# A change to a kernel

A Trainium2 kernel in raw Bass for eight cores. Each change is traced through the code before it is run; then its result is given, and at the end why.

## The inputs

From the reference program:

~~~python
D_MODEL = 2048
BATCH = 4
SEQ = 2048
DEPTH = 1
DEC_BATCH = 128
DEC_SEQ = 1
N_META = 16
D_SSD = D_MODEL
SSD_HEADDIM = 64
SSD_HEADS = D_SSD // SSD_HEADDIM
SSD_GROUPS = 4
SSD_STATE = 128
SSD_CONV = 4
D_SC = D_MODEL
SC_CONV = 3
CHUNK = 128
EPS = 1e-5
D_GN = SSD_GROUPS * SSD_STATE
D_XBC = D_SSD + 2 * D_GN
D_MIX = D_SSD + D_SC
SPLITS = (D_SSD, D_SSD + D_XBC, D_SSD + D_XBC + SSD_HEADS,
          D_SSD + D_XBC + SSD_HEADS + D_SC, D_SSD + D_XBC + SSD_HEADS + 2 * D_SC,
          D_SSD + D_XBC + SSD_HEADS + 3 * D_SC)
D_IN_PROJ = D_SSD + D_XBC + SSD_HEADS + 4 * D_SC
def setup_inputs(seed: int = 0) -> dict:
    key = jax.random.key(seed)
    ks = jax.random.split(key, 20)
    f32 = jnp.float32
    x_prompt = jax.random.normal(ks[0], (BATCH, SEQ, D_MODEL), f32)
    x_sample = jax.random.normal(ks[1], (DEC_BATCH, DEC_SEQ, D_MODEL), f32)
    state_ssm = 0.1 * jax.random.normal(ks[2], (DEPTH, DEC_BATCH, SSD_HEADS, SSD_HEADDIM, SSD_STATE), f32)
    state_ssd_conv = jax.random.normal(ks[3], (DEPTH, DEC_BATCH, SSD_CONV - 1, D_XBC), f32)
    state_short_conv = jax.random.normal(ks[4], (DEPTH, DEC_BATCH, SC_CONV - 1, D_SC), f32)
    meta_tokens = jax.random.normal(ks[5], (N_META, D_MODEL), f32)
    norm_w = 1.0 + 0.02 * jax.random.normal(ks[6], (DEPTH, D_MODEL), f32)
    w_in = jax.random.normal(ks[7], (DEPTH, D_MODEL, D_IN_PROJ), f32) * D_MODEL ** -0.5
    conv_ssd_w = jax.random.normal(ks[8], (DEPTH, SSD_CONV, D_XBC), f32) * SSD_CONV ** -0.5
    conv_ssd_b = 0.02 * jax.random.normal(ks[9], (DEPTH, D_XBC), f32)
    dt0 = jnp.exp(jax.random.uniform(ks[10], (DEPTH, SSD_HEADS), f32) * (math.log(0.1) - math.log(0.001)) + math.log(0.001))
    dt_bias = dt0 + jnp.log(-jnp.expm1(-dt0))
    a_log = jnp.log(jax.random.uniform(ks[11], (DEPTH, SSD_HEADS), f32, 1.0, 16.0))
    d_skip = 1.0 + 0.1 * jax.random.normal(ks[12], (DEPTH, SSD_HEADS), f32)
    ssd_norm_w = 1.0 + 0.02 * jax.random.normal(ks[13], (DEPTH, D_SSD), f32)
    conv_sc_w = jax.random.normal(ks[14], (DEPTH, SC_CONV, D_SC), f32) * SC_CONV ** -0.5
    sc_norm_w = 1.0 + 0.02 * jax.random.normal(ks[15], (DEPTH, D_SC), f32)
    w_out = jax.random.normal(ks[16], (DEPTH, D_MIX, D_MODEL), f32) * D_MIX ** -0.5
    final_norm_w = 1.0 + 0.02 * jax.random.normal(ks[17], (D_MODEL,), f32)
    return {"x_prompt": x_prompt, "x_sample": x_sample, "state_ssm": state_ssm,
            "state_ssd_conv": state_ssd_conv, "state_short_conv": state_short_conv,
            "meta_tokens": meta_tokens, "norm_w": norm_w, "w_in": w_in, "conv_ssd_w": conv_ssd_w,
            "conv_ssd_b": conv_ssd_b, "dt_bias": dt_bias, "a_log": a_log, "d_skip": d_skip,
            "ssd_norm_w": ssd_norm_w, "conv_sc_w": conv_sc_w, "sc_norm_w": sc_norm_w,
            "w_out": w_out, "final_norm_w": final_norm_w}
~~~

## The kernel

This version passes the check below. Parts that the changes do not touch are left out, as marked.

~~~python
import numpy as np
from contextlib import ExitStack
import concourse.bass as bass
import concourse.mybir as mybir
from concourse.bass_utils import run_bass_kernel_spmd
F32 = mybir.dt.float32
BF16 = mybir.dt.bfloat16
AF = mybir.ActivationFunctionType
ALU = mybir.AluOpType
AX = mybir.AxisListType
D = 2048
NE = 1056
HALO0, OWN0 = 16, 32
# ... lines 14 to 17 left out
HALVES = [(32, 544), (544, 1056)]
# ... lines 19 to 23 left out
        self.value, self.after = 0, {}
# ... lines 25 to 27 left out
        self.after[key] = self.value
# ... lines 29 to 32 left out
        self.after[key] = self.value
        return self.handle, 16
    def at(self, *key):
        return self.handle, (self.known[self.name][key] if self.known else 1)
# ... lines 37 to 52 left out
        for (c0, c1) in spans:
# ... lines 54 to 60 left out
def build(known=None):
# ... lines 62 to 88 left out
    JOBS, BLOCKS, OF_JOB, BANK_BEFORE, SLOT, SLOT_BEFORE = jobs_and_blocks()
    JP, JX, JZ, JS = 0, 20, 44, 60
# ... lines 91 to 93 left out
    with ExitStack() as es:
        E = es.enter_context
        def sig(name):
            s = Sig(E(nc.semaphore(name)), name, known)
            sigs[name] = s
            return s
        def sb(name, shape, dt):
            return E(nc.sbuf_tensor("s_" + name, shape, dt))
# ... lines 102 to 107 left out
        d_scr, d_copy, d_fin = sig("d_scr"), sig("d_copy"), sig("d_fin")
        d_rows = [sig("d_rows%d" % b) for b in range(2)]
        d_wout = [sig("d_wout%d" % b) for b in range(2)]
        d_res = [sig("d_res%d" % b) for b in range(9)]
        d_y = sig("d_y")
        bar = sig("bar")
# ... lines 114 to 119 stand in the diff
        pe_buf, act_buf, dve_buf = sig("pe_buf"), sig("act_buf"), sig("dve_buf")
        pe_rows, act_rows = sig("pe_rows"), sig("act_rows")
        pe_ssd, act_ssd, dve_ssd, pool_ssd = sig("pe_ssd"), sig("act_ssd"), sig("dve_ssd"), sig("pool_ssd")
        pe_smp, act_smp, dve_smp = sig("pe_smp"), sig("act_smp"), sig("dve_smp")
        pe_sum, act_sq = sig("pe_sum"), sig("act_sq")
# ... lines 125 to 136 left out
        post_t = sb("post", [128, 24, NE], BF16)
        post = [post_t[:, ct, :] for ct in range(24)]
# ... lines 139 to 142 left out
        gi = sb("gi", [128, 16896], BF16)
        gbc = gi[:, 0:4096].bitcast(F32)
        hnb = [gi[:, 12288 + 2048 * b:14336 + 2048 * b] for b in range(2)]
# ... lines 146 to 156 stand in the diff
        Sb = sb("Sb", [128, 2048], BF16)
        hnTP = post_t[:, 8:24, :]
        St = [post_t[:, 16 + 4 * k:20 + 4 * k, :].rearrange("p a b -> p (a b)").bitcast(F32)[:, 0:2048]
              .rearrange("p (j n) -> p j n", j=16) for k in range(2)]
        cm = sb("cm", [128, 512], F32)
# ... lines 162 to 171 stand in the diff
        dtb_bc, alog_bc = hvec[:, 0:32], hvec[:, 32:64]
        a_bc = sb("a_bc", [128, 32], F32)
        wdt = sb("wdt", [128, 16, 32], BF16)
        dtP = sb("dtP", [128, 8, 32], F32)
        dtaP = sb("dtaP", [128, 8, 32], F32)
        dtO, dtaO = dtP, dtaP
# ... lines 178 to 185 stand in the diff
        svraw = sb("svraw", [128, 16, 16, 3], F32)
        svacc = sb("svacc", [128, 48], F32)
        tsb = sb("tsb", [128, 16, 16], F32)
        xlastP = sb("xlastP", [128, 24, 3], F32)
# ... lines 190 to 196 stand in the diff
        rs16 = sb("rs16", [128, 2, 16], F32)
        smp_f = sb("smp_f", [128, 2048], F32)
        xin = [gi[:, 4096 + 4096 * b:8192 + 4096 * b].bitcast(F32) for b in range(2)] + [Sf, smp_f]
        BtokP = smp_f[:].bitcast(BF16).rearrange("p (c n) -> p c n", c=8)
        xddP = [post[4 + b][:, 0:1024] for b in range(2)]
        sxp = smp_f[:, 0:384].rearrange("p (a b) -> p a b", a=24)
        decx, dtx, xdts, ysT = [smp_f[:, 384 + 256 * i:640 + 256 * i].rearrange("p (a b) -> p a b", a=16) for i in range(4)]
        yg_s = smp_f[:, 1408:1920].rearrange("p (q a b) -> p q a b", q=2, a=16)
        sacc = smp_f[:, 1920:2048].rearrange("p (a b) -> p a b", a=2)
        ps = E(nc.psum_tensor("ps", [128, 4096], F32))
# ... lines 207 to 215 left out
        def bank(i):
# ... lines 217 to 226 stand in the diff
            return cvec[:, 96 + ct:97 + ct]
# ... lines 228 to 299 left out
        def dt_pe(e, batch):
            src, tok0 = (hnTP, 0) if batch == "P" else (hnT, OWN0)
# ... lines 302 to 312 left out
        def dt_dve_sum(e, batch):
            e.wait_ge(*pe_dt.at(batch))
            e.wait_ge(*dve_init.at("a"))
            for n, (R, dt, dta, sums) in enumerate(dt_places(batch)):
                w = sums.shape[1]
                e.tensor_tensor(out=dt[0:R], in0=sums, in1=dtb_bc[0:R, :].unsqueeze(1).to_broadcast([R, w, 32]), op=ALU.add).then_inc(*dve_dt("sum", batch, n))
        def dt_act(e, batch):
            places = dt_places(batch)
            for n, (R, dt, dta, sums) in enumerate(places):
                e.wait_ge(*dve_dt.at("sum", batch, n))
                e.activation(out=dt[0:R], in_=dt[0:R], func=AF.Exp).then_inc(*act_dt("exp", batch, n))
            for n, (R, dt, dta, sums) in enumerate(places):
                e.wait_ge(*act_dt.at("exp", batch, n))
                e.activation(out=dt[0:R], in_=dt[0:R], func=AF.Ln, bias=1.0).then_inc(*act_dt("ln", batch, n))
        def dt_dve(e, batch):
            for n, (R, dt, dta, sums) in enumerate(dt_places(batch)):
                w = sums.shape[1]
                e.wait_ge(*act_dt.at("ln", batch, n))
                if batch == "P":
# ... lines 332 to 344 stand in the diff
                e.wait_ge(*pe_mm.at(OF_JOB[SLOT_BEFORE[j]][-1]))
            e.dma_start(out=Wp[:, 2048 * s:2048 * (s + 1)], in_=w_cols[col_tile(col)]).then_inc(*d_w[s].dma(j))
        def proj_steps_pe(e, n):
            j, kind, c0, c1, bk = BLOCKS[n]
            s, src = SLOT[j], (hnTP if kind == "P" else hnT)
# ... lines 350 to 378 left out
        def conv_evict_act(e, j, n):
            _, kind, c0, c1, bk = BLOCKS[n]
            rb, ct = j % 2, JOBS[j][1]
# ... lines 382 to 387 left out
        def conv_tap_act(e, j):
            ct, rb = JOBS[j][1], j % 2
# ... lines 390 to 460 left out
        def btok_act(e, j):
            e.wait_ge(*pe_pre.at("turned", j))
            e.copy(out=BtokP[:, :, 128 * j:128 * (j + 1)], in_=turned).then_inc(*act_pre("btok", j))
# ... lines 464 to 481 left out
        def first_act(e, j):
            ct = JOBS[j][1]
            e.wait_ge(*pe_pre.at("state", j))
            e.copy(out=Sf[:, 128 * ct:128 * (ct + 1)], in_=bank(5)[:, 0:128]).then_inc(*act_pre("first", j))
            if j == JX - 1:
                e.wait_ge(*act_pre.at("first", j))
                e.copy(out=Sb[:], in_=Sf[:]).then_inc(*act_pre("sb"))
        BUFS = [("x", scv[:, i, 1536 * h:1536 * (h + 1)], 12, i, h) for i in range(3) for h in range(2)]
        BUFS += [("v", ssc[:, i, :], 16, i, 0) for i in range(2)]
        def buffers_sp(e, r):
            kind, src, n, i, h = BUFS[r]
# ... lines 493 to 496 left out
            e.dma_start(out=xin[r % 2][0:16, 0:128 * n], in_=src).then_inc(*d_xin[r % 2].dma("buf", r))
# ... lines 498 to 500 left out
        def buffers_pe(e, r):
            kind, src, n, i, h = BUFS[r]
            pv = bank(7)[:, 0:16 * n].rearrange("p (j t) -> p j t", j=n)
            e.wait_ge(*d_xin[r % 2].at("buf", r))
# ... lines 505 to 511 stand in the diff
        def buffers_act(e, r):
            kind, src, n, i, h = BUFS[r]
            pv = bank(7)[:, 0:16 * n].rearrange("p (j t) -> p j t", j=n)
            e.wait_ge(*pe_buf.at(r))
            if kind == "x":
                e.copy(out=sraw[:, 12 * h:12 * (h + 1), :, i], in_=pv).then_inc(*act_buf(r))
            else:
# ... lines 519 to 661 stand in the diff
            if i < 7:
                e.wait_ge(*dve_ssd.at("add", i, 3))
                e.copy(out=Sb[:], in_=Sf[:]).then_inc(*act_ssd("sb", i))
            yield
        def ssd_mt_dve(e, i, g):
            c0 = chunk(i)[0]
            ab = g % 2
            e.wait_ge(*act_ssd.at("dec", i, g, 1))
# ... lines 670 to 729 stand in the diff
            for q in range(4):
                if q >= 2:
                    e.wait_ge(*act_ssd.at("fin", q - 2))
                for j in range(4 * q, 4 * q + 4):
                    ins = e.transpose(out=bank(5 + q % 2)[:, 128 * (j % 4):128 * (j % 4 + 1)], in_=Sf[:, 128 * j:128 * (j + 1)], identity=identf)
                ins.then_inc(*pe_ssd("fin", q))
        def fin_act(e):
            for q in range(4):
                e.wait_ge(*pe_ssd.at("fin", q))
                e.copy(out=stgf[:, 512 * q:512 * (q + 1)], in_=bank(5 + q % 2)).then_inc(*act_ssd("fin", q))
# ... lines 740 to 779 stand in the diff
            k = b % 2
# ... lines 781 to 786 left out
            e.dma_start(out=Bc[k], in_=scr[b:b + 1, :].to_broadcast([128, 1024])).then_inc(*d_bc[k].dma(b))
        def bctok_sp(e):
            e.wait_ge(*act_smp.at("bc", 1))
            e.dma_start(out=scr, in_=bctok[0:16, :]).then_inc(*d_scr.dma())
            e.wait_ge(*d_scr.at())
        def smp_sp(e):
            e.wait_ge(*dve_ssd.at("add", 7, 3))
# ... lines 794 to 822 left out
        def z_copy_act(e, n):
            j, kind, c0, c1, bk = BLOCKS[n]
# ... lines 825 to 838 left out
        def zn_act(e, k):
            if 0 <= k < 32:
                half, i = k // 16, k % 16
                c0, c1 = HALVES[half]
# ... lines 843 to 849 left out
        def zn_pe(e, k):
            if 0 <= k < 32:
                half, i = k // 16, k % 16
# ... lines 853 to 856 left out
        def zn_dve(e, k):
            if k in (15, 31):
                half = k // 16
                c0, c1 = 512 * half, 512 * (half + 1)
                e.wait_ge(*pe_zn.at(k))
                e.tensor_scalar(out=rstz[:, c0:c1], in0=bank(7), scalar1=1.0 / D, scalar2=EPS, op0=ALU.mult, op1=ALU.add).then_inc(*dve_zn("mean", half))
# ... lines 863 to 865 left out
            elif 38 <= k < 54:
                i = k - 38
                e.wait_ge(*dve_zn.at("rstd"))
                e.scalar_tensor_tensor(out=post[i][:, OWN0:NE], in0=post[i][:, OWN0:NE], scalar=cvec[:, 120 + i:121 + i],
                                       in1=rstz, op0=ALU.mult, op1=ALU.mult).then_inc(*dve_zn("tile", i))
        def sc_square_act(e, f):
            for half, (c0, c1) in enumerate(HALVES):
# ... lines 873 to 885 stand in the diff
                e.activation(out=acc[1][:, c0:c1], in_=acc[1][:, c0:c1], func=AF.Sqrt).then_inc(*act_norm("root", half))
        def sc_norm_dve(e):
            e.wait_ge(*dve_gate.at("sc", OF_JOB[JS + 63][2]))
            for half, (c0, c1) in enumerate(HALVES):
                e.wait_ge(*pe_sum.at(15, half))
                e.tensor_scalar(out=acc[1][:, c0:c1], in0=bank(5 + half), scalar1=1.0 / D, scalar2=EPS, op0=ALU.mult, op1=ALU.add).then_inc(*dve_norm("mean", half))
            for half, (c0, c1) in enumerate(HALVES):
                e.wait_ge(*act_norm.at("root", half))
                e.reciprocal(out=acc[1][:, c0:c1], in_=acc[1][:, c0:c1]).then_inc(*dve_norm("rstd", half))
        def sc_norm_tile_dve(e, f):
            if f == 0:
                e.wait_ge(*dve_norm.at("rstd", 1))
            e.scalar_tensor_tensor(out=ysc[f][:, OWN0:NE], in0=ysc[f][:, OWN0:NE], scalar=cvec[:, 184 + f:185 + f],
                                   in1=acc[1][:, OWN0:NE], op0=ALU.mult, op1=ALU.mult).then_inc(*dve_norm("tile", f))
        def c_act(e, j, n):
            _, kind, c0, c1, bk = BLOCKS[n]
# ... lines 902 to 909 left out
        def h_dve(e, j, n):
            _, kind, c0, c1, bk = BLOCKS[n]
# ... lines 912 to 1113 left out
            e.tensor_tensor(out=oa, in0=oa, in1=bank(n % 6)[0:R, 0:width], op=ALU.add).then_inc(*dve_out("sum", p, ti))
# ... lines 1115 to 1147 left out
        def tensor_program(e):
# ... lines 1149 to 1160 left out
            for j in range(2, JZ):
# ... lines 1162 to 1165 left out
                if j <= JX + 1:
                    turn_pe(e, j - 2)
                if 7 <= j <= JX + 2:
                    state_pe(e, j - 3)
                if 2 <= j <= 18 and j % 2 == 0:
# ... lines 1171 to 1181 stand in the diff
                        next(gate, None)
            fin_pe(e)
            for j in range(JS, JS + 64):
                for b, n in enumerate(OF_JOB[j]):
# ... lines 1186 to 1195 left out
        def scalar_program(e):
            e.wait_ge(*d_cm.at())
            e.copy(out=identb[:], in_=identf).then_inc(*act_init("consts"))
            for t in range(8):
                hn_act(e, t)
                if t:
                    hn_act_out(e, t - 1)
# ... lines 1203 to 1212 stand in the diff
                        dt_act(e, "P")
                    conv_evict_act(e, j, OF_JOB[j][1])
# ... lines 1215 to 1217 left out
                conv_tap_act(e, j)
                if j == 3:
# ... lines 1220 to 1246 stand in the diff
                    z_silu_act(e, 2 * i + 1)
# ... lines 1248 to 1276 left out
        def vector_program(e):
# ... lines 1278 to 1289 left out
            for j in range(JP, JZ):
# ... lines 1291 to 1296 left out
                if j == 26:
# ... lines 1298 to 1303 stand in the diff
            sconv_dve(e)
# ... lines 1305 to 1401 left out
    triL = np.triu(np.ones((128, 128), np.float32))
    triU = np.tril(np.ones((128, 128), np.float32), -1)
# ... lines 1404 to 1438 left out
        b, half = c // 2, c % 2
# ... lines 1440 to 1465 left out
        b, half = c // 2, c % 2
# ... lines 1467 to 1478 left out
~~~

## The check

Each version is built for the chip and then run in the instruction-level simulator with its race detector on. The run must end, and the outputs must be finite and agree with the reference within bounds. A version can fail by a data race, a semaphore race, a deadlock, NaN or inf, wrong values, a read of memory that it has not written, or a refusal by the build. The simulator fills memory that was never written with NaN and refuses most reads of bytes that still belong to an earlier tile.

## Change 1, to the kernel above

~~~diff
--- before.py
+++ after.py
@@ -114,6 +114,7 @@
         act_init, dve_init = sig("act_init"), sig("dve_init")
         act_hn, dve_hn, pe_tr = sig("act_hn"), sig("dve_hn"), sig("pe_tr")
         act_dt, dve_dt, pe_dt = sig("act_dt"), sig("dve_dt"), sig("pe_dt")
+        pe_sums, act_sums, dve_sums = sig("pe_sums"), sig("act_sums"), sig("dve_sums")
         pe_mm, act_ev, dve_ev = sig("pe_mm"), sig("act_ev"), sig("dve_ev")
         act_conv, dve_conv = sig("act_conv"), sig("dve_conv")
         pe_pre, act_pre, dve_pre = sig("pe_pre"), sig("act_pre"), sig("dve_pre")
@@ -146,11 +147,12 @@
         decT = [gi[:, 4160 + 1024 * b:5184 + 1024 * b].rearrange("p (r l) -> p r l", r=8) for b in range(2)]
         MT = [gi[:, 6208 + 1024 * b:7232 + 1024 * b].rearrange("p (r l) -> p r l", r=8) for b in range(2)]
         CTe = [gi[:, 512 * b:512 * (b + 1)].rearrange("p (r l) -> p r l", r=4) for b in range(4)]
-        CBm = gi[:, 9216:9728].rearrange("p (g l) -> p g l", g=4)
-        xdt = gi[:, 9728:11776]
-        xdd = gi[:, 11776:13824]
-        Btok = gi[:, 13824:14336]
-        zraw = [gi[:, 14336:16448].bitcast(F32), gi[:, 2048:4160].bitcast(F32)]
+        Eb = [gi[:, 8256 + 512 * b:8768 + 512 * b].rearrange("p (r l) -> p r l", r=4) for b in range(2)]
+        CBm = gi[:, 9280:9792].rearrange("p (g l) -> p g l", g=4)
+        xdt = gi[:, 9792:11840]
+        xdd = gi[:, 11840:13888]
+        Btok = gi[:, 13888:14400]
+        zraw = [gi[:, 14400:16512].bitcast(F32), gi[:, 2048:4160].bitcast(F32)]
         ysc_t = gi[:, 0:16896].rearrange("p (f t) -> p f t", f=16)
         ysc = [ysc_t[:, f, :] for f in range(16)]
         Sf = sb("Sf", [128, 2048], F32)
@@ -162,10 +164,10 @@
         identf, triL, triU, onesf = cm[:, 0:128], cm[:, 128:256], cm[:, 256:384], cm[:, 384:512]
         identb = sb("identb", [128, 128], BF16)
         onesb = sb("onesb", [128, 128], BF16)
-        triLb = sb("triLb", [128, 128], BF16)
-        dth_all = sb("dth_all", [128, 8, 2, 32], BF16)
+        negacs = sb("negacs", [128, 8, 32], F32)
+        halo_f = sb("halo_f", [128, 2, 32], F32)
+        sel3 = sb("sel3", [96, 32], BF16)
         penb = sb("penb", [128, 128], BF16)
-        negacs = sb("negacs", [128, 32], F32)
         sq16 = sb("sq16", [128, 2, 16, 16], F32)
         cvec = sb("cvec", [128, 216], F32)
         hvec = sb("hvec", [128, 128], F32)
@@ -178,8 +180,6 @@
         dtH = sb("dtH", [16, 2, 32], F32)
         dtS = sb("dtS", [16, 2, 32], F32)
         sm = sb("sm", [128, 8, 32], F32)
-        eacs = sb("eacs", [128, 32], BF16)
-        eacsT = sb("eacsT", [32, 128], BF16)
         ss = sb("ss", [128, 8], F32)
         sxraw = sb("sxraw", [128, 24, 16], F32)
         sraw = gi[:, 12288:15360].bitcast(F32).rearrange("p (a b c) -> p a b c", a=24, b=16)
@@ -190,7 +190,10 @@
         xlastE = sb("xlastE", [128, 24, 3], F32)
         vlast = sb("vlast", [128, 16, 2], F32)
         szs = sb("szs", [128, 16, 16], F32)
-        sqb = [sb("sqb%d" % b, [128, 512], BF16) for b in range(2)]
+        sq_b = sb("sq_b", [128, 1024], BF16)
+        sqb = [sq_b[:, 512 * b:512 * (b + 1)] for b in range(2)]
+        acsT3 = sq_b[0:96, :].rearrange("p (c l) -> p c l", c=8)
+        cd_all = tsb[:].rearrange("p a b -> p (a b)").rearrange("p (c h) -> p c h", c=8)
         dAT = sb("dAT", [32, 2, 16], F32)
         ysn = sb("ysn", [128, 32, 16], BF16)
         junk = sb("junk", [128, 128], F32)
@@ -217,10 +220,8 @@
             return ps[:, 512 * i:512 * (i + 1)]
         def bank_bf(i):
             return ps[:, 512 * i:512 * (i + 1)].bitcast(BF16)
-        b1bf = bank_bf(1)
         xtok_ps = ps[:, 1024:2048].bitcast(BF16).rearrange("p (c t) -> p c t", c=16)
-        btok_ps = bank_bf(0)[:, 0:512].rearrange("p (g t) -> p g t", g=4)
-        sm_ps = bank(1)[:, 128:224]
+        btok_ps = bank_bf(1)[:, 0:512].rearrange("p (g t) -> p g t", g=4)
         def cw(i, ct):
             return cvec[:, 24 * i + ct:24 * i + ct + 1]
         def cb_(ct):
@@ -332,13 +333,51 @@
                     e.tensor_scalar(out=dt[0:R], in0=dt[0:R], scalar1=hvec[:, 64:65], scalar2=None, op0=ALU.mult).then_inc(*dve_dt("mask"))
                     e.wait_ge(*dve_dt.at("mask"))
                 e.tensor_tensor(out=dta[0:R], in0=dt[0:R], in1=a_bc[0:R, :].unsqueeze(1).to_broadcast([R, w, 32]), op=ALU.mult).then_inc(*dve_dt("dta", batch, n))
-            if batch == "O":
-                e.wait_ge(*dve_dt.at("dta", "O", 0))
-                e.tensor_copy(out=dth_all[:, :, 0, :], in_=dtaO[:]).then_inc(*dve_dt("high"))
-                e.wait_ge(*dve_dt.at("high"))
-                e.tensor_copy(out=sm[:], in_=dth_all[:, :, 0, :]).then_inc(*dve_dt("high32"))
-                e.wait_ge(*dve_dt.at("high32"))
-                e.tensor_tensor(out=dth_all[:, :, 1, :], in0=dtaO[:], in1=sm[:], op=ALU.subtract).then_inc(*dve_dt("low"))
+        acs3 = gi[:, 0:768].rearrange("p (c r) -> p c r", c=8)
+        acr = gi[:, 1024:1536].bitcast(F32).rearrange("p (c h) -> p c h", c=8)
+        sums7 = bank(7)[:, 0:256].rearrange("p (c h) -> p c h", c=8)
+        def sums_pe(e, part):
+            flat = dtaO[:].rearrange("p c h -> p (c h)")
+            if part == 0:
+                e.wait_ge(*dve_dt.at("dta", "O", 2))
+                e.matmul(bank(7)[:, 0:256], lhsT=triU, rhs=flat, start=True, stop=True)
+                e.matmul(bank(7)[:, 256:512], lhsT=onesf, rhs=flat, start=True, stop=True).then_inc(*pe_sums(part))
+            elif part == 1:
+                e.wait_ge(*act_sums.at("total"))
+                e.matmul(bank(7)[:, 0:256], lhsT=triL, rhs=flat, start=True, stop=True)
+                e.matmul(bank(7)[0:16, 256:288], lhsT=triU[0:16, 0:16], rhs=dtH[:, 1, :], start=True, stop=True)
+                e.matmul(bank(7)[:, 288:320], lhsT=onesf[0:16, :], rhs=dtH[:, 1, :], start=True, stop=True).then_inc(*pe_sums(part))
+            else:
+                e.wait_ge(*dve_sums.at("low"))
+                e.wait_ge(*act_sums.at("htotal"))
+                for c in range(8):
+                    ins = e.transpose(out=bank_bf(7)[0:96, 128 * c:128 * (c + 1)], in_=acs3[:, c, :], identity=identb[:])
+                ins.then_inc(*pe_sums(part))
+        def sums_act(e, part):
+            e.wait_ge(*pe_sums.at(part))
+            if part == 0:
+                e.activation(out=sm[:], in_=sums7, func=AF.Exp).then_inc(*act_sums("end"))
+                e.activation(out=cd_all, in_=bank(7)[:, 256:512].rearrange("p (c h) -> p c h", c=8), func=AF.Exp).then_inc(*act_sums("total"))
+            elif part == 1:
+                e.activation(out=negacs[:], in_=sums7, func=AF.Copy, scale=-1.0).then_inc(*act_sums("negacs"))
+                e.activation(out=halo_f[0:16, 0, :], in_=bank(7)[0:16, 256:288], func=AF.Exp).then_inc(*act_sums("hend"))
+                e.activation(out=halo_f[:, 1, :], in_=bank(7)[:, 288:320], func=AF.Exp).then_inc(*act_sums("htotal"))
+            else:
+                e.copy(out=acsT3, in_=bank_bf(7)[0:96, :].rearrange("p (c l) -> p c l", c=8)).then_inc(*act_sums("acsT3"))
+        def sums_dve(e, part):
+            if part == 0:
+                e.wait_ge(*act_sums.at("end"))
+                e.tensor_tensor(out=sm[:], in0=sm[:], in1=dtO[:], op=ALU.mult).then_inc(*dve_sums("w2"))
+            else:
+                e.wait_ge(*act_sums.at("htotal"))
+                e.tensor_tensor(out=halo_f[0:16, 0, :], in0=halo_f[0:16, 0, :], in1=dtH[:, 0, :], op=ALU.mult).then_inc(*dve_sums("hw2"))
+                e.tensor_scalar(out=acr, in0=negacs[:], scalar1=-1.0, scalar2=None, op0=ALU.mult).then_inc(*dve_sums("acs"))
+                for k, name in enumerate(("high", "mid", "low")):
+                    e.wait_ge(*dve_sums.at("acs" if k == 0 else "rest%d" % k))
+                    e.tensor_copy(out=acs3[:, :, 32 * k:32 * k + 32], in_=acr).then_inc(*dve_sums(name))
+                    if k < 2:
+                        e.wait_ge(*dve_sums.at(name))
+                        e.tensor_tensor(out=acr, in0=acr, in1=acs3[:, :, 32 * k:32 * k + 32], op=ALU.subtract).then_inc(*dve_sums("rest%d" % (k + 1)))
         def w_pool(e, j):
             s, col = SLOT[j], JOBS[j][2]
             if SLOT_BEFORE[j] is not None:
@@ -505,7 +544,7 @@
             if r >= 1:
                 e.wait_ge(*act_buf.at(r - 1))
             else:
-                e.wait_ge(*dve_dt.at("sum", "O", 2))
+                e.wait_ge(*act_sums.at("acsT3"))
             for j in range(n):
                 ins = e.transpose(out=pv[:, j, :], in_=xin[r % 2][0:16, 128 * j:128 * (j + 1)], identity=identf[0:16, 0:16])
             ins.then_inc(*pe_buf(r))
@@ -519,143 +558,129 @@
                 e.copy(out=svraw[:, :, :, i], in_=pv).then_inc(*act_buf(r))
         def chunk(i):
             if i < 0:
-                return HALO0, 16, dtH[:, 0, :], dtH[:, 1, :]
-            return OWN0 + 128 * i, 128, dtO[:, i, :], dtaO[:, i, :]
-        def quarter(g, hh):
-            qq = 2 * g + hh
-            return qq % 4, (0 if qq % 2 == 0 else 2), (1 if qq % 2 == 0 else 3)
+                return HALO0, 16, dtH[:, 0, :], halo_f[0:16, 0, :], halo_f[:, 1, :]
+            return OWN0 + 128 * i, 128, dtO[:, i, :], sm[:, i, :], cd_all[:, i, :]
+        STATE_BANK = (0, 1, 4, 5)
         def ssd_seg_pe(e, i, g):
-            dth = dth_all[:, i, :, :]
-            for r in range(8):
-                h = 8 * g + r
-                outp = bank(4 + r // 4)[:, 128 * (r % 4):128 * (r % 4 + 1)]
-                if r % 4 == 0:
-                    if g == 0 and i >= 0:
-                        e.wait_ge(*dve_ssd.at("add", i - 1, 3))
-                    if g >= 1:
-                        e.wait_ge(*act_ssd.at("dec", i, g - 1, r // 4))
-                for hl in range(2):
-                    e.matmul(outp, lhsT=dth[:, hl, h:h + 1].to_broadcast([128, 128]), rhs=triLb[:], start=(hl == 0), stop=False)
-                ins = e.matmul(outp, lhsT=identb[:], rhs=penb[:], start=False, stop=True)
-                if r % 4 == 3:
-                    ins.then_inc(*pe_ssd("seg", i, g, r // 4))
-        def ssd_cte_pe(e, i, g):
-            for hh in range(2):
-                cbi, eb, yb = quarter(g, hh)
-                if (g, hh) == (0, 0):
-                    e.wait_ge(*act_ssd.at("btok", i))
-                if (g, hh) == (0, 1):
+            for half in range(2):
+                if g == 0 and i == 0:
+                    e.wait_ge(*act_sums.at("acsT3"))
+                if g == 0:
+                    e.wait_ge(*dve_ssd.at("add", i - 1, 2 + half))
+                else:
+                    e.wait_ge(*act_ssd.at("dec", i, g - 1, half))
+                for r in range(4):
+                    h = 8 * g + 4 * half + r
+                    e.matmul(bank(4 + half)[:, 128 * r:128 * (r + 1)], lhsT=sel3[:, h:h + 1].to_broadcast([96, 128]),
+                             rhs=acsT3[:, i, :], start=(r == 0), stop=False)
+                e.matmul(bank(4 + half).rearrange("p (r l) -> p r l", r=4), lhsT=identb[:], rhs=penb[:].unsqueeze(1).to_broadcast([128, 4, 128]),
+                         start=False, stop=True).then_inc(*pe_ssd("seg", i, g, half))
+        def ssd_abc_pe(e, i, g):
+            for half in range(2):
+                if g == 0:
                     e.wait_ge(*dve_ssd.at("xdt", i))
-                if g >= 1:
-                    e.wait_ge(*dve_ssd.at("cte", i, g - 1, hh))
-                for r4 in range(4):
-                    h = 8 * g + 4 * hh + r4
-                    ins = e.matmul(bank(eb)[:, 128 * r4:128 * (r4 + 1)], lhsT=identb[0:32, h:h + 1].to_broadcast([32, 128]),
-                                   rhs=eacsT[:], start=True, stop=True)
-                ins.then_inc(*pe_ssd("e", i, g, hh))
+                else:
+                    e.wait_ge(*act_ssd.at("e", i, g - 1, half))
+                for r in range(4):
+                    h = 8 * g + 4 * half + r
+                    ins = e.matmul(bank(2 + half)[:, 128 * r:128 * (r + 1)], lhsT=sel3[:, h:h + 1].to_broadcast([96, 128]),
+                                   rhs=acsT3[:, i, :], start=True, stop=True)
+                ins.then_inc(*pe_ssd("abc", i, g, half))
         def ssd_y_pe(e, i, g):
             ab = g % 2
             e.wait_ge(*dve_ssd.at("mt", i, g))
             for hh in range(2):
-                cbi, eb, yb = quarter(g, hh)
+                q = 2 * g + hh
                 e.wait_ge(*dve_ssd.at("cte", i, g, hh))
                 if g >= 1:
                     e.wait_ge(*dve_ssd.at("y", i, g - 1, hh))
+                elif hh == 0:
+                    e.wait_ge(*dve_ssd.at("cbm", i))
+                else:
+                    e.wait_ge(*act_ssd.at("btok", i))
                 for t2 in range(2):
                     tt = 2 * hh + t2
-                    yps = bank(yb)[:, 128 * t2:128 * (t2 + 1)]
+                    yps = bank(hh)[:, 128 * t2:128 * (t2 + 1)]
                     for hp in range(2):
                         r = 2 * tt + hp
                         h = 8 * g + r
                         e.matmul(yps[64 * hp:64 * hp + 64, :], lhsT=xdt[:, 64 * h:64 * h + 64], rhs=MT[ab][:, r, :], start=True, stop=False)
-                        ins = e.matmul(yps[64 * hp:64 * hp + 64, :], lhsT=Sb[:, 64 * h:64 * h + 64], rhs=CTe[cbi][:, r - 4 * hh, :], start=False, stop=True)
+                        ins = e.matmul(yps[64 * hp:64 * hp + 64, :], lhsT=Sb[:, 64 * h:64 * h + 64], rhs=CTe[q % 4][:, r - 4 * hh, :], start=False, stop=True)
                 ins.then_inc(*pe_ssd("y", i, g, hh))
+        def ssd_xtok_pe(e, i):
+            c0, L = chunk(i)[0:2]
+            if i == 0:
+                e.wait_ge(*dve_ssd.at("xdd", i - 1))
+            elif i > 0:
+                e.wait_ge(*act_ssd.at("e", i - 1, 3, 1))
+            for ct in range(16):
+                ins = e.transpose(out=xtok_ps[0:L, ct, :], in_=post[ct][:, c0:c0 + L], identity=identb[:])
+            ins.then_inc(*pe_ssd("xtok", i))
         def ssd_pe(e, i):
-            c0, L, dt_ap, dta_ap = chunk(i)
+            c0, L = chunk(i)[0:2]
             with_y = i >= 0
-            if i >= 0:
-                e.wait_ge(*dve_ssd.at("add", i - 1, 3))
-                e.wait_ge(*act_ssd.at("btok", i - 1))
-            e.matmul(sm_ps[0:L, 0:32], lhsT=triU[0:L, 0:L], rhs=dta_ap, start=True, stop=True)
-            ins = e.matmul(sm_ps[:, 32:64], lhsT=onesf[0:L, :], rhs=dta_ap, start=True, stop=True)
-            if with_y:
-                ins = e.matmul(sm_ps[0:L, 64:96], lhsT=triL[0:L, 0:L], rhs=dta_ap, start=True, stop=True)
-            ins.then_inc(*pe_ssd("sums", i))
-            if with_y:
+            if i < 0:
+                ssd_xtok_pe(e, i)
+            else:
+                e.wait_ge(*dve_ssd.at("add", i - 1, 0))
                 for g in range(4):
                     ins = e.matmul(bank(0)[:, 128 * g:128 * (g + 1)], lhsT=post[16 + g][:, c0:c0 + 128],
                                    rhs=post[20 + g][:, c0:c0 + 128], start=True, stop=True)
                 ins.then_inc(*pe_ssd("cb", i))
-            for ct in range(16):
-                ins = e.transpose(out=xtok_ps[0:L, ct, :], in_=post[ct][:, c0:c0 + L], identity=identb[:])
-            ins.then_inc(*pe_ssd("xtok", i))
-            yield 4
-            if with_y:
-                e.wait_ge(*act_ssd.at("negacs", i))
-                e.transpose(out=b1bf[0:32, 0:128], in_=eacs[:], identity=identb[:]).then_inc(*pe_ssd("eacst", i))
-                e.wait_ge(*dve_ssd.at("cbm", i))
+                e.wait_ge(*dve_ssd.at("add", i - 1, 1))
             for g in range(4):
                 ins = e.transpose(out=btok_ps[0:L, g, :], in_=post[16 + g][:, c0:c0 + L], identity=identb[:])
             ins.then_inc(*pe_ssd("btok", i))
-            yield 0
+            yield 4
             if with_y:
                 ssd_seg_pe(e, i, 0)
+                ssd_abc_pe(e, i, 0)
+                yield 4
                 ssd_seg_pe(e, i, 1)
+                ssd_abc_pe(e, i, 1)
                 yield 4
-                e.wait_ge(*act_ssd.at("eacst", i))
-                ssd_cte_pe(e, i, 0)
+                ssd_y_pe(e, i, 0)
                 ssd_seg_pe(e, i, 2)
+                ssd_abc_pe(e, i, 2)
                 yield 4
-                ssd_cte_pe(e, i, 1)
-                ssd_y_pe(e, i, 0)
-                yield 4
+                ssd_y_pe(e, i, 1)
                 ssd_seg_pe(e, i, 3)
-                ssd_cte_pe(e, i, 2)
-                yield 0
-                ssd_y_pe(e, i, 1)
-                ssd_cte_pe(e, i, 3)
+                ssd_abc_pe(e, i, 3)
                 yield 4
                 ssd_y_pe(e, i, 2)
                 ssd_y_pe(e, i, 3)
-                yield 0
-                e.wait_ge(*dve_ssd.at("y", i, 3, 1))
             e.wait_ge(*act_ssd.at("btok", i))
+            if i < 7:
+                ssd_xtok_pe(e, i + 1)
             e.wait_ge(*dve_ssd.at("xdd", i))
             for g in range(4):
-                e.matmul(bank(2 + g), lhsT=Btok[0:L, 128 * g:128 * (g + 1)], rhs=xdd[0:L, 512 * g:512 * (g + 1)],
+                if with_y and g < 2:
+                    e.wait_ge(*dve_ssd.at("y", i, 3, g))
+                if with_y and g >= 2:
+                    e.wait_ge(*act_ssd.at("dec", i, 3, g - 2))
+                e.matmul(bank(STATE_BANK[g]), lhsT=Btok[0:L, 128 * g:128 * (g + 1)], rhs=xdd[0:L, 512 * g:512 * (g + 1)],
                          start=True, stop=True).then_inc(*pe_ssd("state", i, g))
             yield 4
         def ssd_dec_act(e, i, g):
             ab = g % 2
-            for r in range(8):
-                h = 8 * g + r
-                if r % 4 == 0:
-                    e.wait_ge(*pe_ssd.at("seg", i, g, r // 4))
-                    if r == 0 and g >= 2:
-                        e.wait_ge(*dve_ssd.at("mt", i, g - 2))
-                ins = e.activation(out=decT[ab][:, r, :], in_=bank(4 + r // 4)[:, 128 * (r % 4):128 * (r % 4 + 1)],
-                                   func=AF.Exp, bias=negacs[:, h:h + 1])
-                if r % 4 == 3:
-                    ins.then_inc(*act_ssd("dec", i, g, r // 4))
+            for half in range(2):
+                e.wait_ge(*pe_ssd.at("abc", i, g, half))
+                if g >= 1:
+                    e.wait_ge(*dve_ssd.at("cte", i, g - 1, half))
+                e.activation(out=Eb[half], in_=bank(2 + half).rearrange("p (r l) -> p r l", r=4), func=AF.Exp).then_inc(*act_ssd("e", i, g, half))
+                if g >= 2 and half == 0:
+                    e.wait_ge(*dve_ssd.at("mt", i, g - 2))
+                for r in range(4):
+                    h = 8 * g + 4 * half + r
+                    ins = e.activation(out=decT[ab][:, 4 * half + r, :], in_=bank(4 + half)[:, 128 * r:128 * (r + 1)],
+                                       func=AF.Exp, bias=negacs[:, i, h:h + 1])
+                ins.then_inc(*act_ssd("dec", i, g, half))
         def ssd_act(e, i):
-            c0, L, dt_ap, dta_ap = chunk(i)
-            with_y = i >= 0
-            dend, cd = sm[0:L, 1, :], sm[:, 2, :]
-            e.wait_ge(*pe_ssd.at("sums", i))
-            if i >= 0:
-                e.wait_ge(*dve_ssd.at("w2", i - 1))
-                e.wait_ge(*pool_ssd.at(i - 1))
-            e.activation(out=dend, in_=sm_ps[0:L, 0:32], func=AF.Exp).then_inc(*act_ssd("dend", i))
-            e.activation(out=cd, in_=sm_ps[:, 32:64], func=AF.Exp).then_inc(*act_ssd("cd", i))
-            if with_y:
-                e.activation(out=eacs[:], in_=sm_ps[:, 64:96], func=AF.Exp).then_inc(*act_ssd("eacs", i))
-                e.activation(out=negacs[:], in_=sm_ps[:, 64:96], func=AF.Copy, scale=-1.0).then_inc(*act_ssd("negacs", i))
-                e.wait_ge(*pe_ssd.at("eacst", i))
-                e.copy(out=eacsT[:], in_=b1bf[0:32, 0:128]).then_inc(*act_ssd("eacst", i))
+            L = chunk(i)[1]
             e.wait_ge(*pe_ssd.at("btok", i))
             e.copy(out=Btok[0:L, :], in_=btok_ps[0:L].rearrange("p g t -> p (g t)")).then_inc(*act_ssd("btok", i))
-            if with_y:
-                e.wait_ge(*act_ssd.at("negacs", i))
+            yield
+            if i >= 0:
                 for g in range(4):
                     ssd_dec_act(e, i, g)
                     yield
@@ -670,60 +695,62 @@
             if g >= 2:
                 e.wait_ge(*pe_ssd.at("y", i, g - 2, 1))
             e.tensor_tensor(out=MT[ab], in0=decT[ab], in1=CBm[:, g, :].unsqueeze(1).to_broadcast([128, 8, 128]), op=ALU.mult).then_inc(*dve_ssd("mt", i, g))
+        def ssd_cte_dve(e, i, g):
+            c0 = chunk(i)[0]
             for hh in range(2):
-                cbi, eb, yb = quarter(g, hh)
-                e.wait_ge(*pe_ssd.at("e", i, g, hh))
-                e.tensor_tensor(out=CTe[cbi], in0=bank(eb).rearrange("p (r l) -> p r l", r=4),
-                                in1=post[20 + g][:, c0:c0 + 128].unsqueeze(1).to_broadcast([128, 4, 128]), op=ALU.mult).then_inc(*dve_ssd("cte", i, g, hh))
+                e.wait_ge(*act_ssd.at("e", i, g, hh))
+                if g >= 2:
+                    e.wait_ge(*pe_ssd.at("y", i, g - 2, hh))
+                e.tensor_tensor(out=CTe[(2 * g + hh) % 4], in0=Eb[hh], in1=post[20 + g][:, c0:c0 + 128].unsqueeze(1).to_broadcast([128, 4, 128]),
+                                op=ALU.mult).then_inc(*dve_ssd("cte", i, g, hh))
         def ssd_y_dve(e, i, g):
             c0 = chunk(i)[0]
             for hh in range(2):
-                cbi, eb, yb = quarter(g, hh)
                 e.wait_ge(*pe_ssd.at("y", i, g, hh))
                 for t2 in range(2):
                     ct = 4 * g + 2 * hh + t2
-                    yps = bank(yb)[:, 128 * t2:128 * (t2 + 1)]
+                    yps = bank(hh)[:, 128 * t2:128 * (t2 + 1)]
                     ins = e.scalar_tensor_tensor(out=post[ct][:, c0:c0 + 128], in0=post[ct][:, c0:c0 + 128], scalar=cvec[:, 200 + ct:201 + ct],
                                                  in1=yps, op0=ALU.mult, op1=ALU.add)
                 ins.then_inc(*dve_ssd("y", i, g, hh))
         def ssd_dve(e, i):
-            c0, L, dt_ap, dta_ap = chunk(i)
+            c0, L, dt_ap, w2 = chunk(i)[0:4]
             with_y = i >= 0
-            dend, w2 = sm[0:L, 1, :], sm[0:L, 3, :]
             xt3 = xtok_ps[0:L].rearrange("p c t -> p (c t)").rearrange("p (h q) -> p h q", h=32)
+            e.wait_ge(*pe_ssd.at("xtok", i))
+            e.tensor_tensor(out=xdd[0:L, :].rearrange("p (h q) -> p h q", h=32), in0=xt3,
+                            in1=w2.unsqueeze(2).to_broadcast([L, 32, 64]), op=ALU.mult).then_inc(*dve_ssd("xdd", i))
             if with_y:
                 e.wait_ge(*pe_ssd.at("cb", i))
                 e.tensor_tensor(out=CBm, in0=bank(0).rearrange("p (g l) -> p g l", g=4),
                                 in1=triL.unsqueeze(1).to_broadcast([128, 4, 128]), op=ALU.mult).then_inc(*dve_ssd("cbm", i))
-            e.wait_ge(*act_ssd.at("dend", i))
-            e.tensor_tensor(out=w2, in0=dt_ap, in1=dend, op=ALU.mult).then_inc(*dve_ssd("w2", i))
-            e.wait_ge(*pe_ssd.at("xtok", i))
-            e.wait_ge(*dve_ssd.at("w2", i))
-            e.tensor_tensor(out=xdd[0:L, :].rearrange("p (h q) -> p h q", h=32), in0=xt3,
-                            in1=w2.unsqueeze(2).to_broadcast([L, 32, 64]), op=ALU.mult).then_inc(*dve_ssd("xdd", i))
-            if with_y:
                 e.tensor_tensor(out=xdt[0:L, :].rearrange("p (h q) -> p h q", h=32), in0=xt3,
                                 in1=dt_ap.unsqueeze(2).to_broadcast([L, 32, 64]), op=ALU.mult).then_inc(*dve_ssd("xdt", i))
-                e.wait_ge(*act_ssd.at("eacst", i))
+                e.wait_ge(*dve_ssd.at("xdt", i))
+                ssd_cte_dve(e, i, 0)
                 ssd_mt_dve(e, i, 0)
+                ssd_cte_dve(e, i, 1)
                 ssd_mt_dve(e, i, 1)
                 ssd_y_dve(e, i, 0)
+                ssd_cte_dve(e, i, 2)
                 ssd_mt_dve(e, i, 2)
                 ssd_y_dve(e, i, 1)
+                ssd_cte_dve(e, i, 3)
                 ssd_mt_dve(e, i, 3)
                 ssd_y_dve(e, i, 2)
                 ssd_y_dve(e, i, 3)
-            sb0 = 2
             e.wait_ge(*pool_ssd.at(i))
             for g in range(4):
                 e.wait_ge(*pe_ssd.at("state", i, g))
-                e.tensor_tensor(out=Sf[:, 512 * g:512 * (g + 1)], in0=Sf[:, 512 * g:512 * (g + 1)], in1=bank(sb0 + g), op=ALU.add).then_inc(*dve_ssd("add", i, g))
+                e.tensor_tensor(out=Sf[:, 512 * g:512 * (g + 1)], in0=Sf[:, 512 * g:512 * (g + 1)], in1=bank(STATE_BANK[g]), op=ALU.add).then_inc(*dve_ssd("add", i, g))
         def ssd_pool(e, i):
-            e.wait_ge(*act_ssd.at("cd", i))
             if i >= 0:
                 e.wait_ge(*act_ssd.at("sb", i - 1))
+            else:
+                e.wait_ge(*act_pre.at("sb"))
+                e.wait_ge(*act_sums.at("htotal"))
             e.tensor_tensor(out=Sf[:].rearrange("p (h q) -> p h q", h=32), in0=Sf[:].rearrange("p (h q) -> p h q", h=32),
-                            in1=sm[:, 2, :].unsqueeze(2).to_broadcast([128, 32, 64]), op=ALU.mult).then_inc(*pool_ssd(i))
+                            in1=chunk(i)[4].unsqueeze(2).to_broadcast([128, 32, 64]), op=ALU.mult).then_inc(*pool_ssd(i))
         def fin_pe(e):
             e.wait_ge(*dve_ssd.at("add", 7, 3))
             e.wait_ge(*act_ev.at(OF_JOB[JS][0] - 1))
@@ -740,40 +767,44 @@
         def fin_sp(e):
             e.wait_ge(*act_ssd.at("fin", 3))
             e.dma_start(out=ssm_fin.rearrange("(j p) n -> p j n", p=128), in_=stgf.rearrange("p (j n) -> p j n", j=16)).then_inc(*d_fin.dma())
-        def smp_prep_pe(e):
-            e.wait_ge(*act_smp.at("da"))
-            for q in range(2):
-                src = dtS[:, 1, :] if q == 0 else dtS[:, 0, :]
-                ins = e.transpose(out=bank(4)[0:32, 16 * q:16 * (q + 1)], in_=src, identity=identf[0:16, 0:16])
-            ins.then_inc(*pe_smp("dat"))
+        def spread_pe(e, part):
+            if part == 0:
+                e.wait_ge(*act_smp.at("da"))
+                e.wait_ge(*act_buf.at(len(BUFS) - 1))
+                for q in range(2):
+                    ins = e.transpose(out=bank(7)[0:32, 16 * q:16 * (q + 1)], in_=dtS[:, 1 - q, :], identity=identf[0:16, 0:16])
+                ins.then_inc(*pe_smp("dat"))
+                return
             e.wait_ge(*act_smp.at("dat"))
             for q in range(2):
-                pv = bank(4 + q)[:, 0:256].rearrange("p (j b) -> p j b", j=16)
+                pv = bank(7)[:, 256 * q:256 * q + 256].rearrange("p (j b) -> p j b", j=16)
                 for j in range(16):
                     for hp in range(2):
                         h = 2 * j + hp
                         ins = e.matmul(pv[64 * hp:64 * hp + 64, j, :], lhsT=identf[0:32, h:h + 1].to_broadcast([32, 64]),
                                        rhs=dAT[:, q, :], start=True, stop=True)
-                ins.then_inc(*pe_smp("spread", q))
+            ins.then_inc(*pe_smp("spread"))
+        def spread_act(e, part):
+            if part == 0:
+                e.wait_ge(*pe_smp.at("dat"))
+                e.copy(out=dAT[:].rearrange("h q b -> h (q b)"), in_=bank(7)[0:32, 0:32]).then_inc(*act_smp("dat"))
+                return
+            e.wait_ge(*pe_smp.at("spread"))
+            for q in range(2):
+                e.copy(out=(decx if q == 0 else dtx), in_=bank(7)[:, 256 * q:256 * q + 256].rearrange("p (j b) -> p j b", j=16)).then_inc(*act_smp("spread", q))
+        def bc_pe(e):
             for q in range(8):
-                if q % 4 == 0:
-                    e.wait_ge(*act_smp.at("spread", q // 4))
                 ins = e.transpose(out=bank(4 + q // 4)[0:16, 128 * (q % 4):128 * (q % 4 + 1)], in_=sxp[:, 16 + q, :], identity=identf)
                 if q % 4 == 3:
                     ins.then_inc(*pe_smp("bc", q // 4))
             e.wait_ge(*act_smp.at("bc", 1))
-        def smp_prep_act(e):
-            e.activation(out=dtS[:, 1, :], in_=dtS[:, 1, :], func=AF.Exp).then_inc(*act_smp("da"))
-            e.wait_ge(*pe_smp.at("dat"))
-            e.copy(out=dAT[:].rearrange("h q b -> h (q b)"), in_=bank(4)[0:32, 0:32]).then_inc(*act_smp("dat"))
-            for q in range(2):
-                e.wait_ge(*pe_smp.at("spread", q))
-                e.copy(out=(decx if q == 0 else dtx), in_=bank(4 + q)[:, 0:256].rearrange("p (j b) -> p j b", j=16)).then_inc(*act_smp("spread", q))
+        def bc_act(e):
             for q in range(2):
                 e.wait_ge(*pe_smp.at("bc", q))
                 e.copy(out=bctok[0:16, 512 * q:512 * (q + 1)], in_=bank(4 + q)[0:16, :]).then_inc(*act_smp("bc", q))
         def smp_prep_dve(e):
             e.wait_ge(*act_smp.at("spread", 1))
+            e.wait_ge(*act_conv.at("ssilu"))
             e.tensor_tensor(out=xdts, in0=sxp[:, 0:16, :], in1=dtx, op=ALU.mult).then_inc(*dve_smp("xdt"))
             e.memset(ysT.rearrange("p a b -> p (a b)"), 0.0).then_inc(*dve_smp("clear"))
         def smp_load_sp(e, b):
@@ -873,13 +904,13 @@
                 e.wait_ge(*dve_gate.at("sc", OF_JOB[JS + 4 * f + 3][2]))
                 if f >= 1:
                     e.wait_ge(*pe_sum.at(f - 1, half))
-                e.activation(out=sqb[half][:], in_=ysc[f][:, c0:c1], func=AF.Square).then_inc(*act_sq(f, half))
+                e.activation(out=sqb[half], in_=ysc[f][:, c0:c1], func=AF.Square).then_inc(*act_sq(f, half))
         def sc_sum_pe(e, f):
             for half in range(2):
                 e.wait_ge(*act_sq.at(f, half))
                 if f == 0:
                     e.wait_ge(*act_ssd.at("fin", 3))
-                e.matmul(bank(5 + half), lhsT=onesb[:], rhs=sqb[half][:], start=(f == 0), stop=(f == 15)).then_inc(*pe_sum(f, half))
+                e.matmul(bank(5 + half), lhsT=onesb[:], rhs=sqb[half], start=(f == 0), stop=(f == 15)).then_inc(*pe_sum(f, half))
         def sc_norm_act(e):
             for half, (c0, c1) in enumerate(HALVES):
                 e.wait_ge(*dve_norm.at("mean", half))
@@ -1171,11 +1202,15 @@
                     hn_pe(e, 8 + (j - 2) // 2)
                 if j == 25:
                     dt_pe(e, "O")
-                if 29 <= j < 37:
-                    buffers_pe(e, j - 29)
+                if j in (28, 30, 32):
+                    sums_pe(e, (j - 28) // 2)
+                if 33 <= j < 41:
+                    buffers_pe(e, j - 33)
+                if j >= 41 and j < 43:
+                    spread_pe(e, j - 41)
             barrier(e, 0, "pe")
             gate = z_steps_pe(e)
-            smp_prep_pe(e)
+            bc_pe(e)
             for i in range(-1, 8):
                 for room in ssd_pe(e, i):
                     for _ in range(room if i >= 0 else 0):
@@ -1203,10 +1238,21 @@
             hn_act_out(e, 7)
             e.wait_ge(*d_const.at(1))
             e.copy(out=onesb[:], in_=onesf)
-            e.copy(out=triLb[:], in_=triL)
             e.activation(out=penb[:], in_=triU, func=AF.Copy, scale=-30000.0)
+            for k in range(3):
+                e.copy(out=sel3[32 * k:32 * k + 32, :], in_=identf[32 * k:32 * k + 32, 32 * k:32 * k + 32])
             e.activation(out=a_bc[:], in_=alog_bc, func=AF.Exp).then_inc(*act_init("a"))
             for j in range(JP, JZ):
+                if 3 <= j <= 6:
+                    btok_act(e, j - 3)
+                if 8 <= j <= JX + 3:
+                    first_act(e, j - 4)
+                if j in (29, 31, 33):
+                    sums_act(e, (j - 29) // 2)
+                if 34 <= j < 42:
+                    buffers_act(e, j - 34)
+                if 42 <= j < 44:
+                    spread_act(e, j - 42)
                 if j < 2:
                     conv_evict_act(e, j, OF_JOB[j][0])
                     if j == 0:
@@ -1220,27 +1266,24 @@
                     decay_act(e)
                 if j >= 1:
                     conv_silu_act(e, j - 1)
-                if 3 <= j <= 6:
-                    btok_act(e, j - 3)
-                if 8 <= j <= JX + 3:
-                    first_act(e, j - 4)
                 if 1 <= j <= 17 and j % 2:
                     hn_act(e, 8 + (j - 1) // 2)
                 if 3 <= j <= 19 and j % 2:
                     hn_act_out(e, 8 + (j - 3) // 2)
                 if j == 26:
                     dt_act(e, "O")
-                if 30 <= j < 38:
-                    buffers_act(e, j - 30)
+                if j == 29:
+                    e.wait_ge(*dve_dt.at("dta", "O", 1))
+                    e.activation(out=dtS[:, 1, :], in_=dtS[:, 1, :], func=AF.Exp).then_inc(*act_smp("da"))
             conv_silu_act(e, JZ - 1)
             sconv_act(e)
             barrier(e, 0, "act")
-            smp_prep_act(e)
+            bc_act(e)
             gate = iter(range(OF_JOB[JZ][0], OF_JOB[JS][0]))
             for i in range(-1, 8):
                 for part, _ in enumerate(ssd_act(e, i)):
                     if i >= 0:
-                        for _ in range((0, 1, 1, 3, 1)[part]):
+                        for _ in range(1):
                             z_copy_act(e, next(gate))
                 if i >= 0:
                     z_silu_act(e, 2 * i)
@@ -1298,6 +1341,10 @@
                     dt_dve_sum(e, "O")
                 if j == 27:
                     dt_dve(e, "O")
+                if j == 30:
+                    sums_dve(e, 0)
+                if j == 31:
+                    sums_dve(e, 1)
                 conv_dve(e, j)
                 if 1 <= j <= 17 and j % 2:
                     hn_dve(e, 8 + (j - 1) // 2)
~~~

### Trace

1. Inventory in diff order.
- Adds `pe_sums, act_sums, dve_sums`.
- In `gi`, adds `Eb` at 8256:9280, shifts `CBm, xdt, xdd, Btok, zraw[0]` up by 64.
- Drops `triLb, dth_all, eacs, eacsT`. `negacs` becomes [128,8,32]; adds `halo_f`, `sel3`.
- `sqb` and `acsT3` share `sq_b`; `cd_all` aliases `tsb`.
- `btok_ps` moves from bank 0 to bank 1.
- Adds `sums_pe/act/dve` on bank 7, j=28..33; buffers move four jobs later.
- Rewrites the SSD chunk: seg banks 4/5, abc and xtok banks 2/3, y banks 0/1, states in 0,1,4,5.
- Sample spread moves to bank 7, j=41..43; `btok_act`, `first_act` move to the top of the ACT loop.

2. Space. In `gi`, `MT[1]` ends at 8256, `Eb` at 9280, `CBm` at 9792, `xdt` at 11840, `xdd` at 13888, `Btok` at 14400, `zraw[0]` at 16512, below 16896. Elsewhere 1728 bytes per partition go and 1344 come. No overlap.

3. Prologue sums, bank 7. PE j=28 waits `dve_dt.at("dta", "O", 2)`, the last of three places. ACT j=29 (top) reads both halves; PE j=30 waits `"total"`, the later ACT read. ACT j=31 reads three regions; PE j=32 waits `"low"` and `"htotal"`. ACT j=33 copies; PE j=33 `buffers_pe` waits `"acsT3"`. Each rewrite of the bank follows its last reader. Every ACT top at j needs only the end of PE job j-1, so no loop forms.

4. Does the `dtS` exponential at j=29 wait far enough with `"dta", "O", 1`? The place order is left out, and the sample may be place 2. However, `sums_act(e, 0)` is earlier in the same ACT iteration and waits `pe_sums.at(0)`, which PE raises after `"dta", "O", 2`. The order holds transitively.

5. `sums_dve(1)`: `acr` = -`negacs`, then high, mid and low. Each copy waits `"acs"` or `"rest%d"`, and each in-place subtract waits the copy before it. So every same-engine read-after-write here has its semaphore, which the Trainium skill's VectorE page names as one thing that removes the stale read. `acs3` (0:768) and `acr` (1024:1536) lie in `gbc`; the printed tile work `hn_dve` ends at j=17.

6. Arithmetic. `triL` is upper triangular, so `lhsT=triL` gives inclusive prefix sums; `triU` (strictly lower) gives the sum after each row. `sel3` holds three stacked 32x32 identities, so column h sums the three bf16 parts of head h: out[m,l]=acs[l]. With bias -acs[s] and the penalty where s>l, `decT` is right. `Eb`=exp(acs[l]) is the factor formerly spread from `eacsT`. `w2` and `cd_all` match the old `dend*dt` and `cd`; `halo_f` does the same for 16 rows.

7. Seg accumulation: only r=0 has `start`, and r=1..3 write other columns with `start=False`. The PSUM page says the first-matmul flag clears the bits of the whole 2 KiB bank over the written quadrants, and that a clear bit means overwrite. All four write 128 partitions, so columns 128:512 are overwritten; the N=512 penalty then adds onto set bits. Correct.

8. SSD banks at i=-1. xtok takes banks 2/3, btok bank 1. PE waits `act btok`, then `ssd_xtok_pe(0)` waits `xdd(-1)`, the only reader of banks 2/3. State goes to 0,1,4,5; `bc_pe` ended by waiting `"bc", 1`, so 4/5 are free.

9. Middle chunk, i=3. cb waits `add(2,0)`, btok `add(2,1)`, seg halves `add(2,2)` and `add(2,3)`: banks 0,1,4,5 each. abc g=0 waits `xdt(3)`, after `xdd(3)` on DVE, so xtok is read. abc g>=1 waits `e(g-1)`, seg g>=1 waits `dec(g-1)`. y waits `cbm` (bank 0) and ACT `btok` (bank 1), then `y(g-1,hh)`. State waits `y(3,0)`, `y(3,1)`, `dec(3,0)`, `dec(3,1)`. xtok(4) waits `e(3,3,1)`. All closed.

10. Suspicion: xtok(4) is issued before state(3), so might DVE overwrite `xdd` while state(3) reads it? `ssd_dve(3)` waits all four `state(3,g)` before its adds, and `ssd_dve(4)` follows in the queue. Closed.

11. Other reuse. `Eb` and `decT` at g=0 carry no direct wait, but ACT waits `abc(i,0)`, which waited `xdt(i)`, issued on DVE after `cte` and `mt` of the last chunk. `CTe` at g>=2 waits `y(g-2,hh)`; at g=0 DVE has seen state(i-1). `mt0` reads `CBm` after the `xdt` wait, which counts past `cbm`. `Sb`: y waits `cte`, which needs `e(i,0)`, which ACT issues after `sb(i-1)`. `Btok` rewrite waits `pe btok(i)`, after state(i-1) on PE, and matmuls complete in program order.

12. Gate interleaving. PE yields 4 six times per chunk, 24 as before (old list: 4,0,4,4,4,0,4,0,4). ACT yields 1+4+1=6 times one copy; the old tuple also summed to 6. ACT copy0 follows btok and PE block 0; dec0 needs seg/abc after block 0; dec3 needs seg3, after block 3. `y_pe(2)` needs `mt2`, which needs dec2 and y(0,1). `y_pe(3)` needs DVE y2, whose predecessors `cte3, mt3` need dec3. No cycle, last chunk included (xtok skipped at i=7).

13. Pool: i=-1 waits `act_pre.at("sb")` and `"htotal"`; later trips wait `sb(i-1)`, after `add(i-1,3)`. `cd_all` precedes `"htotal"` on ACT.

14. Spread: PE j=41 waits `act_buf(7)`, done at ACT j=41 top from PE j=40. `dat` and `spread` alternate through bank 7. `decx`/`dtx` in `smp_f` replace `BtokP`, last read at PE j=22. `bc_pe` lost its spread waits but now reads only `sxp` and writes 4/5 after the barrier. `smp_prep_dve` gains an `"ssilu"` wait; that key's increment is left out.

15. Moved `first_act(j-4)` needs `state_pe` from PE j-1; `btok_act(j-3)` needs `turn_pe` from PE j-1. Both are reachable.

16. Remaining: uses of `tsb` are left out. A `tsb` write between j=29 and Pool's last decay would spoil `cd_all`; no printed line makes one.

17. Weighing: no fault is found in the printed lines. The riskiest new access is the early xtok into banks 2/3 with `xdd` reuse, closed by `e.wait_ge(*pe_ssd.at("state", i, g))`. The unseen `tsb` users leave the main doubt. The forecast is a pass.

Verdict before the run: it passes the check (chance of passing: 75 in 100).

### Result

The version passed the check. It also gave the right result on a Trainium2 chip.

## Why change 1 passed

A near version failed with a data race:

~~~text
PsumBankConflict: PSUM bank conflict (core 0): PE WRITE(ps) and the earlier Activation READ(ps) both use PSUM bank 7, partitions 0-31, and nothing orders them: the earlier instruction is Activation instruction #251 and engine PE is only synchronized with Activation instructions through #246.
Prior Instruction I-10734 : ACT TensorCopy out=[dt.bfloat16@s_sq_b_set:[[1024, 96], [1, 1024]]] in=[dt.bfloat16@ps_set+7168:[[8192, 96], [1, 1024]]]  update:S[act_sums]++1
[cut]
~~~

From that version to this one (the hunks that bear on the fault; 8 others are left out):

~~~diff
--- before.py
+++ after.py
@@ -544,5 +545,5 @@
                 e.wait_ge(*act_buf.at(r - 1))
             else:
-                e.wait_ge(*dve_dt.at("sum", "O", 2))
+                e.wait_ge(*act_sums.at("acsT3"))
             for j in range(n):
                 ins = e.transpose(out=pv[:, j, :], in_=xin[r % 2][0:16, 128 * j:128 * (j + 1)], identity=identf[0:16, 0:16])
~~~

In the prologue bank 7 passes from the three parts of the sums to the state buffers and then to the sample spread. The riskiest step is from the sums to the state buffers. At j = 33 ACT runs `sums_act(e, 2)`, whose `e.copy(out=acsT3, in_=bank_bf(7)[0:96, :]...` reads the bank. At the same j PE runs `buffers_pe(e, 0)`, whose transposes write it. PE's earlier wait there, `act_sums.at("htotal")` at j = 32, covers the ACT reads through part 1 but not the part-2 copy. The r = 0 branch holds the order with `e.wait_ge(*act_sums.at("acsT3"))`.

The near version had `e.wait_ge(*dve_dt.at("sum", "O", 2))` there, a DVE count older than all the sums. The message names the ACT read: a TensorCopy into `s_sq_b_set` over 96 partitions from `ps_set+7168`, updating `act_sums`. Bank 7 starts at 7 × 1024 = 7168 bf16 elements, so this is the `acsT3` copy. PE knew ACT only through #246, and the copy is #251. The PE write is cut off; in the printed lines the next PE write to bank 7 after part 2 is the first buffer transpose, and the shown hunk changes the wait before it.

The rule is in the message: two engines on one bank need an order. The Trainium skill's PSUM page says the same per bank and quadrant, and that a TensorE write at the same time as a ScalarE read there raises an error on the chip. The near version on a chip: not run.

The trace in hindsight. The forecast was right. Step 3 decided it: it put the ACT copy and `buffers_pe` both at j = 33 and closed the pair with `"acsT3"`. The last step called the early xtok the riskiest access; the near run failed at the bank 7 handover instead, which step 3 had closed for this version. Steps 14 and 16 rested on left-out lines: the `"ssilu"` increment, and the users of `tsb`. The pass settles these for the simulator, and the reported chip run gave the right values.

To carry over. When new work is put into a PSUM bank ahead of an existing user, check that the existing user's first write waits for the new work's last reader, not for the reader it followed before.
